# A change to a kernel

A Trainium2 kernel in Tile. Each change is traced through the code before it is run; then its result is given, and at the end why.

## The inputs

From the reference program:

~~~python
D_MODEL = 1024
BATCH = 1
SEQ = 128
DEPTH = 1
DEC_BATCH = 1
DEC_SEQ = 1024
PAST_LEN = 128
GRID_W = 64
HEAD_DIM = 64
WIDTH_A = D_MODEL // 2
N_HEADS_A = WIDTH_A // HEAD_DIM
WIN_R = 8
WIN_C = 16
WIDTH_B = D_MODEL // 4
N_GROUPS_B = 4
GROUP_B = WIDTH_B // N_GROUPS_B
WIDTH_C = D_MODEL // 4
POOL_WINDOWS = (2, 4, 8, 16)
GROUP_C = WIDTH_C // len(POOL_WINDOWS)
Q_BLOCK = 128
EPS = 1e-6
NEG_INF = -1e30
BASE_W = 4 * WIDTH_A + 2 * WIDTH_B + 2 * WIDTH_C
IN_WIDTH = BASE_W + 3 * D_MODEL
SPLIT_POINTS = (WIDTH_A, 2 * WIDTH_A, 3 * WIDTH_A, 4 * WIDTH_A,
                4 * WIDTH_A + WIDTH_B, 4 * WIDTH_A + 2 * WIDTH_B,
                4 * WIDTH_A + 2 * WIDTH_B + WIDTH_C, BASE_W,
                BASE_W + D_MODEL, BASE_W + 2 * D_MODEL)
kernel_name = 'hybrid_natten_fnet_pool_diffusion_step'
_drawn_inputs = setup_inputs
def setup_inputs(seed: int = 0) -> dict:
    key = jax.random.key(seed)
    ks = jax.random.split(key, 20)
    def nrm(k, shape, s):
        return jax.random.normal(k, shape, jnp.float32) * s
    return {
        'x_prompt': nrm(ks[0], (BATCH, SEQ, D_MODEL), 1.0),
        'x_sample': nrm(ks[1], (DEC_BATCH, DEC_SEQ, D_MODEL), 1.0),
        'cache_k': nrm(ks[2], (DEC_BATCH, DEPTH, N_HEADS_A, PAST_LEN, HEAD_DIM), 1.0),
        'cache_v': nrm(ks[3], (DEC_BATCH, DEPTH, N_HEADS_A, PAST_LEN, HEAD_DIM), 1.0),
        'c': nrm(ks[4], (DEC_BATCH, D_MODEL), 1.0),
        'c_ctx': nrm(ks[5], (D_MODEL,), 1.0),
        'norm_g': 1.0 + nrm(ks[6], (DEPTH, D_MODEL), 0.02),
        'w_ada': nrm(ks[7], (DEPTH, D_MODEL, 3 * D_MODEL), 0.5 * D_MODEL ** -0.5),
        'b_ada': nrm(ks[8], (DEPTH, 3 * D_MODEL), 0.01),
        'w_in': nrm(ks[9], (DEPTH, D_MODEL, IN_WIDTH), D_MODEL ** -0.5),
        'q_norm_g': 1.0 + nrm(ks[10], (DEPTH, HEAD_DIM), 0.02),
        'k_norm_g': 1.0 + nrm(ks[11], (DEPTH, HEAD_DIM), 0.02),
        'rpb': nrm(ks[12], (DEPTH, N_HEADS_A, 2 * WIN_R - 1, 2 * WIN_C - 1), 0.1),
        'w_fnet': nrm(ks[13], (DEPTH, WIDTH_B, WIDTH_B), WIDTH_B ** -0.5),
        'w_pool': nrm(ks[14], (DEPTH, len(POOL_WINDOWS), GROUP_C, GROUP_C), GROUP_C ** -0.5),
        'pool_scale': 1.0 + nrm(ks[15], (DEPTH, WIDTH_C), 0.02),
        'p_a': nrm(ks[16], (DEPTH, WIDTH_A, D_MODEL), WIDTH_A ** -0.5),
        'p_b': nrm(ks[17], (DEPTH, WIDTH_B, D_MODEL), WIDTH_B ** -0.5),
        'p_c': nrm(ks[18], (DEPTH, WIDTH_C, D_MODEL), WIDTH_C ** -0.5),
        'w_o': nrm(ks[19], (DEPTH, D_MODEL, D_MODEL), D_MODEL ** -0.5),
    }
def setup_inputs(seed=0):
    import zlib
    import numpy as np
    out = dict(_drawn_inputs(seed))
    spreads = {}
    factors = {'cache_k': 8.0,
     'cache_v': 7.521,
     'norm_g': 2.832,
     'b_ada': 4.419,
     'q_norm_g': 8.0,
     'k_norm_g': 2.739,
     'rpb': 8.0,
     'pool_scale': 8.0}
    for name, (base, spread) in spreads.items():
        noise = np.random.default_rng([zlib.crc32(name.encode()), seed]).standard_normal(out[name].shape)
        drawn = base * np.exp(spread * noise) if base else spread * noise
        out[name] = __import__('jax').numpy.asarray(drawn.astype(out[name].dtype))
    for name, factor in factors.items():
        out[name] = (out[name] * factor).astype(out[name].dtype)
    return out
~~~

## The kernel

This version passes the check below. Parts that the changes do not touch are left out, as marked.

~~~python
from contextlib import ExitStack
import ml_dtypes
import numpy as np
import concourse.bass as bass
import concourse.tile as tile
from concourse import mybir
from concourse.masks import make_identity
from concourse._compat import with_exitstack
F32 = mybir.dt.float32
F32R = mybir.dt.float32r
F16 = mybir.dt.float16
BF16 = mybir.dt.bfloat16
# ... lines 13 to 16 left out
P = 128
D = 1024
KT = 8
NS = 1024
NT = 1152
CH = 384
# ... lines 23 to 27 left out
UW = 1184
UOFF = (8, 8 + 1024 + 16)
WU = 768
NR = 6
NWA = 6
@with_exitstack
def mixer_layer(ctx: ExitStack, tc: tile.TileContext, xs, xp, smalls, qgrow, kgrow, bgate, wss, wgate, w1, w3, pw, wo,
# ... lines 35 to 37 left out
    V, S, G, T = nc.vector, nc.scalar, nc.gpsimd, nc.tensor
    pers = ctx.enter_context(tc.tile_pool(name="pers", bufs=1))
    wctx = ctx.enter_context(ExitStack())
    wp = wctx.enter_context(tc.tile_pool(name="wp", bufs=1))
    pctx = ctx.enter_context(ExitStack())
    dr = ctx.enter_context(tc.tile_pool(name="dr", bufs=1, space=bass.MemoryType.DRAM))
    BANKS = {}
    psum = {}
    def banks(name, **counts):
        pctx.close()
# ... lines 48 to 58 stand in the diff
        V.tensor_copy(hi[:, :n], raw[:, :n])
        V.tensor_tensor(lo[:, :n], raw[:, :n], hi[:, :n].bitcast(F32), op=ALU.subtract)
        return hi, lo
# ... lines 62 to 71 left out
        V.tensor_scalar(x.bitcast(I32), x.bitcast(I32), 0x7F800000, None, op0=ALU.bitwise_and)
# ... lines 73 to 87 left out
        S.activation(hi, raw, AF.Copy, scale=sc_[:, 0:1])
        V.scalar_tensor_tensor(lo, raw, sc_[:, 0:1], hi, op0=ALU.mult, op1=ALU.subtract)
    def prep(pieces, name):
        unit = {"w": []}
        raws = []
        for i, src in enumerate(pieces):
            n = src.shape[-1]
            raw = wp.tile([P, WU], F32, tag="wr", name=f"wr_{name}{i}", bufs=NR)
# ... lines 96 to 112 left out
        for i, raw in enumerate(raws):
# ... lines 114 to 119 left out
    def prep_pair(p):
        return prep([w1[p, i] for i in range(4)], f"q{p}")
    def prep_m(m, name):
        return prep([w3[m][:, 0:512], w3[m][:, 512:1024]], name)
    def run(g, n=99):
        r = None
        for _ in range(n):
            x = next(g, None)
            if x is None:
                break
            r = x
        return r
# ... lines 132 to 159 left out
    with tc.tile_pool(name="hp", bufs=1, side="right") as hp:
        hh, hl = [], []
        for i in range(2):
            hh.append(hp.tile([P, 4, NT], F16, name=f"hh{i}"))
            hl.append(hp.tile([P, 4, NT], F16, name=f"hl{i}"))
        def hk(z, k, a):
            return z[k // 4][:, k % 4, a]
        def m_step(pt, wu, c, k):
            a = slice(c * CH, (c + 1) * CH)
# ... lines 169 to 191 stand in the diff
            for k in range(KT):
                m_step(pt, wus, c, k)
        with tc.tile_pool(name="qkv", bufs=1) as qkv:
            def p1_mm(pt, t, wu, k, first, last):
                a = slice(t * P, (t + 1) * P)
# ... lines 197 to 199 left out
            def new_pair(p, wu):
                inv = wu["inv"]
                g = qkv.tile([P, 4, 64], F32, tag="grow", name=f"grow{p}", bufs=2)
                gs4 = qkv.tile([P, 4], F32, tag="gs4", name=f"gs4{p}", bufs=2)
                for i, (row, sc_) in enumerate(((qgb, qs_), (kgb, ks_))):
                    V.tensor_scalar(gs4[:, 2 * i:2 * i + 2], sc_[:, 2 * p:2 * p + 2], inv, None, op0=ALU.mult)
                    V.tensor_tensor(g[:, 2 * i:2 * i + 2], row.unsqueeze(1).to_broadcast([P, 2, 64]),
                                    gs4[:, 2 * i:2 * i + 2].unsqueeze(2).to_broadcast([P, 2, 64]), op=ALU.mult)
                f = qkv.tile([P, 4], F32, tag="vf", name=f"vf{p}", bufs=3)
                i8, sv, un, scv = (f[:, i:i + 1] for i in range(4))
                V.tensor_scalar(i8, inv, 0.125, None, op0=ALU.mult)
                V.tensor_tensor(sv, vrec[:, p:p + 1], inv, op=ALU.mult)
                V.tensor_tensor(sv, sv, svb, op=ALU.min)
                pow2(sv)
                V.reciprocal(un, sv)
                V.tensor_tensor(un, un, inv, op=ALU.mult)
                V.reciprocal(scv, un)
                v16 = qkv.tile([P, 9, 2, 2, 64], F16, tag="v16", name=f"v16{p}", bufs=2)
                return {"p": p, "g": g, "inv": inv, "i8": i8, "sv": sv, "un": un, "scv": scv, "v": v16, "toks": {},
                        "v16": v16.rearrange("p t h c d -> p t (h c d)")}
            steps = {"n": 0, "todo": {}, "pool": 0}
            def later(d, f, *a):
                steps["todo"].setdefault(steps["n"] + max(1, d), []).append((f, a))
            def tick():
                steps["n"] += 1
                for f, a in steps["todo"].pop(steps["n"], ()):
                    f(*a)
            def p1_done(c, t, pt, wait):
# ... lines 228 to 254 left out
                def first_part():
                    S.copy(t16[:, :, 0], tkv)
                def second_part():
                    V.tensor_tensor(t16[:, :, 1], tkv, t16[:, :, 0], op=ALU.subtract)
                    c["toks"][t] = t16
                n = steps["n"]
# ... lines 261 to 268 stand in the diff
                    pt = bank(tags.get(t, "p1"), f"p1_{p}_{t}")
                    for k in range(KT):
                        p1_mm(pt, t, wu, k, k == 0, k == KT - 1)
                        tick()
                        if k == KT - 1:
                            p1_done(c, t, pt, wait)
                        yield
            man = ExitStack()
            man.enter_context(tc.manual_schedule())
            with tc.tile_pool(name="st", bufs=1) as st:
                sm = st.tile([44, P], F32, name="sm")
# ... lines 280 to 303 left out
                def xnorms(ts):
                    ss = xss[ts] = st.tile([P, 4], F32, tag="xss", name=f"xss{ts[0]}", bufs=2)
                    n = len(ts)
                    for i, t in enumerate(ts):
                        sq = st.tile([P, D], BF16, tag="xsq", name=f"xsq{t}", bufs=1)
                        S.activation(sq, xt[t], AF.Square, scale=1.0 / 32, accum_out=ss[:, i:i + 1])
                    G.tensor_scalar(ss[:, :n], ss[:, :n], EPS, None, op0=ALU.add)
                    G.tensor_tensor(ss[:, :n], ss[:, :n], mhalf[:, :n], op=ALU.pow)
                def xscale(ts):
# ... lines 313 to 319 stand in the diff
                    n = len(ts) * P
                    for k in range(KT):
                        pt = bank(("s", "pt", "s")[k % 3], f"xt{k}_{ts[0]}")
                        for i, t in enumerate(ts):
# ... lines 324 to 470 left out
                wu0 = wu = run(prep0, 2)
                make_h(0)
                inverse_of(wu["sc"])
                c0 = None
                pts = [bank(ebank[t], f"p1_0_{t}") for t in range(early)]
                for k in range(6):
# ... lines 477 to 491 left out
                    if k == 5:
                        make_h(7)
                        c0 = new_pair(0, wu)
                for t in range(early):
                    for k in (6, 7):
                        p1_mm(pts[t], t, wu, k, False, k == KT - 1)
                        tick()
# ... lines 499 to 504 stand in the diff
                    p = c["p"]
                    g = at.tile([P, 1008], F32, tag="gt", name=f"gt{p}_{hd}", bufs=3)
                    src = bass.AP(tensor=rpbp.tensor, offset=(2 * p + hd) * 23 * 63,
# ... lines 508 to 520 left out
                def cached_k(c, hd):
# ... lines 522 to 533 left out
                def cached_v(c):
# ... lines 535 to 556 left out
                def group_k(c, g):
# ... lines 558 to 570 left out
                def setup_prompt(c):
# ... lines 572 to 577 left out
                    zb = at.tile([P, 2, P], F16, tag="pqb", name=f"pqb{p}", bufs=2)
                    swapped(zb, z[:, 2:4])
                    c["pq"] = z, zb
                def windows(c):
                    for w in range(4):
                        t_ = at.tile([P, 4, 256], F16, tag="vw", name=f"vw{c['p']}_{w}", bufs=6)
                        for i in range(4):
                            r0 = (i % 2) * 64 + KC0[w]
                            nc.sync.dma_start(t_[i * 32:(i + 1) * 32], c["v16"][r0:r0 + 32, i // 2:8:2, :])
                        c["vw"].append(t_)
# ... lines 588 to 594 stand in the diff
                        m = mk[:, rb * 3 + ct]
                        c0 = GC0[ct]
                        if rb == 0:
                            G.memset(b[:, 12:16, :], 0.0)
                            G.tensor_tensor(b[:, 0:12, :], m, g(4, 16), op=ALU.subtract)
# ... lines 600 to 605 left out
                def stage_a(it):
                    p, hd, rb, cb = it["p"], it["hd"], it["rb"], it["cb"]
# ... lines 608 to 611 left out
                    if rb == 2:
                        z, zb = c["pq"]
# ... lines 614 to 626 left out
                    V.tensor_tensor_reduce(out=sn, in0=pS, in1=bt.rearrange("p a b -> p (a b)"), op0=ALU.add,
                                           op1=ALU.min, scale=1.0, scalar=3e38, accum_out=mn)
                    vx = [c["vw"][cb][:, g, hs2] for g in range(4)]
                    vcx = c["vc"][:, CROT[cb], hs2]
                    it.update(sn=sn, mn=mn, n=512, vl=[vx[0], vx[1], vx[2], vcx] if rb == 0 else [vx[1], vx[2], vcx, vx[3]])
# ... lines 632 to 642 stand in the diff
                    for j in range(n // P):
                        T.transpose(pt[:, j * P:(j + 1) * P], it["e"][:, j * P:(j + 1) * P], ident)
                    pts = it["pts"] = at.tile([P, 2, 512], F16, tag="pts", name=f"pts{tag}", bufs=2)
                    S.copy(pts[:, 0, :n], pt[:, :n])
                def stage_c2(it):
                    n, pts = it["n"], it["pts"]
                    V.tensor_tensor(pts[:, 1, :n], it["pt"][:, :n], pts[:, 0, :n], op=ALU.subtract)
                def stage_d(it):
                    tag, n, c = it["tag"], it["n"], it["c"]
# ... lines 652 to 658 stand in the diff
                    pairs = ((0, 0), (0, 1), (1, 0))
                    for j in range(nk):
# ... lines 661 to 667 stand in the diff
                    p, hd, rb, cb = it["p"], it["hd"], it["rb"], it["cb"]
                    if hd == 1:
                        py = bank("po", f"py{it['tag']}")
                        T.transpose(py[:, :P], c["yt"][rb, cb], ident)
                        if rb == 2:
                            S.copy(c["yT"][:, NS:], py[:, :P])
                        else:
                            dst = c["yT"][:, rb * 512:(rb + 1) * 512].rearrange("p (r b c) -> p b r c", r=8, b=4)[:, cb]
# ... lines 676 to 700 stand in the diff
                NI = len(ORDER)
                items = [dict(p=p, hd=hd, rb=rb, cb=cb, tag=f"{p}_{hd}_{rb}_{cb}", last=(i == NI - 1))
                         for p in range(4) for i, (hd, rb, cb) in enumerate(ORDER)]
                pairs = [c0, None, None, None]
                BIASES = []
                for hd, rb, cb in ORDER:
                    if rb < 2 and (hd, rb, CTYPE[cb]) not in BIASES:
# ... lines 708 to 768 stand in the diff
                            yield
                ch = chain()
                def fill(n):
# ... lines 772 to 784 stand in the diff
                            load_bias(pairs[it["p"] + 1], 1)
                        it["c"] = pairs[it["p"]]
# ... lines 787 to 794 stand in the diff
                    if 0 <= j < len(items):
                        stage_c(items[j])
                    if 0 <= j - 1 < len(items):
# ... lines 798 to 814 stand in the diff
                for i in ids:
                    th[i] = pool.tile([P, NT], F32R, name=f"{pre}th{i}")
                    tl[i] = pool.tile([P, NT], F32R, name=f"{pre}tl{i}")
            def silu_chunk(pz, dst, wu):
                S.activation(dst, pz[:, :CH], AF.Sigmoid, scale=wu["inv"])
                V.scalar_tensor_tensor(dst, pz[:, :CH], wu["inv"], dst, op0=ALU.mult, op1=ALU.mult)
            def gate_chunk(zs, y, dh, dl, a):
                V.tensor_tensor(zs, zs, y[:, a], op=ALU.mult)
                S.copy(dh[:, a], zs)
                G.tensor_tensor(dl[:, a], zs, dh[:, a].bitcast(F32), op=ALU.subtract)
            t_tiles(bctx.enter_context(tc.tile_pool(name="tc", bufs=1, side="right", **TW)), (2, 3))
            with ExitStack() as cctx:
                bo = cctx.enter_context(tc.tile_pool(name="bo", bufs=1, **TW))
                ictx = cctx.enter_context(ExitStack())
                bp = ictx.enter_context(tc.tile_pool(name="bp", bufs=1, **TW))
                zb = [0]
                def z_chunk(zs, i, name, c):
                    pz = bank("p1" if zb[0] % 2 == 0 else "s", f"{name}_{c}")
                    zb[0] += 1
                    if c == 0:
                        m_ahead(i, -1)
                    m_chunk(pz, munits[i], c)
                    m_ahead(i, c)
                    silu_chunk(pz, zs[:, c * CH:(c + 1) * CH], munits[i])
                def new_zs(name):
                    return bo.tile([P, NT], F32, tag="zs", name=f"zs{name}", bufs=3)
                def two(pool, src, shape, name, tag, lo_eng=V):
                    hi = pool.tile(shape, F32R, tag=tag + "h", name=name + "h", bufs=1)
                    lo = pool.tile(shape, F32R, tag=tag + "l", name=name + "l", bufs=1)
# ... lines 844 to 849 stand in the diff
                    if i < 2:
                        G.memset(u[:, 0:8], 0.0)
                        G.memset(u[:, 1032:1048], 0.0)
                        G.memset(u[:, 1176:1184], 0.0)
# ... lines 854 to 868 stand in the diff
                    u = us[i]
                    s2 = bp.tile([P, UW], F32, tag="pl", name=f"s2_{i}", bufs=3)
                    e.memset(s2[:, 0:1], 0.0)
                    e.tensor_tensor(s2[:, 1:UW], u[:, 0:UW - 1], u[:, 1:UW], op=ALU.add)
                    s4 = bp.tile([P, UW], F32, tag="pl", name=f"s4_{i}", bufs=3)
# ... lines 874 to 878 left out
                    s8 = bp.tile([P, UW], F32, tag="pl", name=f"s8_{i}", bufs=3)
                    e.tensor_tensor(s8[:, 4:UW - 4], s4[:, 2:UW - 6], s4[:, 6:UW - 2], op=ALU.add)
                    s16 = bp.tile([P, UW], F32, tag="pl", name=f"s16_{i}", bufs=3)
# ... lines 882 to 896 left out
                def pool_out(i, dh, dl, zs):
                    y = bo.tile([P, NT], F32, tag="u", name=f"yc{i}", bufs=4)
                    for c in range(3):
                        a = slice(c * CH, (c + 1) * CH)
                        pt = bank("pt", f"yc{i}_{c}")
# ... lines 902 to 917 stand in the diff
                    pt = bank("pt", f"W{ct}")
                    T.matmul(pt[:, 0:256], dch[:, 0], wf[:, ct], start=True, stop=True)
                    T.matmul(pt[:, 256:512], dch[:, 1], wf[:, ct], start=True, stop=True)
                    S.copy(Wh[:, ct], pt)
                    V.tensor_tensor(Wl[:, ct], pt, Wh[:, ct].bitcast(F32), op=ALU.subtract)
# ... lines 923 to 926 left out
                for ct in range(2):
                    u = us[2 + ct]
                    v = u[:, 8:1032]
                    V.tensor_tensor(ue[:, ct, 1:512], v[:, 1:512], v[:, 513:1024][:, ::-1], op=ALU.add)
                    S.copy(ue[:, ct, 0:513:512], v[:, 0:513:512])
                    V.tensor_tensor(uo[:, ct, 1:512], v[:, 1:512], v[:, 513:1024][:, ::-1], op=ALU.subtract)
# ... lines 933 to 943 stand in the diff
                HALVES = dict(oe=(2, 256, dse, 256), ee=(3, 0, dce, 258), oo=(2, 256, dso, 256), eo=(2, 0, dco, 256))
                def fold(name):
# ... lines 946 to 993 left out
                    return qs
                zbs = [new_zs("b0"), new_zs("b1")]
# ... lines 996 to 1002 stand in the diff
                next_z()
                a_ = over_channels("oe", *f_)
# ... lines 1005 to 1036 left out
                for jt in range(2):
# ... lines 1038 to 1042 left out
                    S.copy(yb[jt][:, NS:NT], pt[:, :P])
                ictx.close()
                t_tiles(bctx.enter_context(tc.tile_pool(name="tb", bufs=1, side="right", **TW)), (0, 1))
                for c in range(3):
# ... lines 1047 to 1052 stand in the diff
                    a = slice(c * CH, (c + 1) * CH)
                    pt = bank(("p1", "s", "pt")[c], f"pp{br}{m}_{c}")
                    for i, k in enumerate(ks):
                        u, o = pu[i]
                        b = slice(o, o + P)
                        mm3(pt[:, :CH], u[0][:, b], u[1][:, b], th[k][:, a], tl[k][:, a], i == 0, i == len(ks) - 1)
                    e = pool.tile([P, CH], F32, tag="pe", name=f"pe{br}{m}_{c}", bufs=bufs)
# ... lines 1060 to 1070 stand in the diff
                G.memset(ones, 1.0)
                brow = gp.tile([1, D], F32, name="brow")
                nc.sync.dma_start(brow, bgate)
                wgs = {}
                def load_wg(m):
                    wgs[m] = gp.tile([P, D], F32, tag="wg", name=f"wg{m}", bufs=3)
                    nc.sync.dma_start(wgs[m], wgate[m])
                def add_wg(m):
                    for c in range(2):
                        if m == 0:
                            V.tensor_scalar(acc[c], wgs[m], sil[:, 0, c:c + 1], None, op0=ALU.mult)
                        else:
                            V.scalar_tensor_tensor(acc[c], wgs[m], sil[:, m, c:c + 1], acc[c], op0=ALU.mult, op1=ALU.add)
                def gate_rows(c, n):
                    a = slice(n * 512, (n + 1) * 512)
                    pt = bank("po", f"gb{c}{n}")
                    T.matmul(pt, ones, acc[c][:, a], start=True, stop=True)
# ... lines 1088 to 1093 stand in the diff
                    br, c0 = (("c", 6), ("b", 4))[i]
# ... lines 1095 to 1123 stand in the diff
        G0 = {"a": 12, "b": 20, "c": 28}
        gunits = {}
        def gate_load(n):
            pr, bi = units[n]
            br = "cba"[bi]
            raws = []
            for i in (0, 1):
                raw = w2.tile([P, 1024], F32, tag="rw", name=f"rw_{br}{pr}{i}", bufs=6)
# ... lines 1132 to 1141 left out
        HN = NT // 2
        QN = HN // 2
        tctx = ctx.enter_context(ExitStack())
        tpool = tctx.enter_context(tc.tile_pool(name="tw", bufs=1, side="right", **TW))
# ... lines 1146 to 1169 stand in the diff
                    return tw[n_][0][:, k, a], tw[n_][1][:, k, a]
                i, j = {"11": (0, 0), "t1": (0, 1), "21": (1, 0), "22": (1, 1)}[n_]
                a = slice(j * HN + q * QN, j * HN + (q + 1) * QN)
                return hh[i][:, k, a], hl[i][:, k, a]
            with tc.tile_pool(name="tt", bufs=1, **TW) as tt:
# ... lines 1175 to 1201 left out
                for m in range(8):
                    u = load_unit(pw[m][:, 0:512], 512, f"pa{m}")
                    p_products("a", m, [(u, i * P) for i in range(4)], range(4), tt, 2)
                    combos(m // 2, m % 2)
                    if m in (0, 2):
                        gate_load(m // 2)
                    if m == 4:
# ... lines 1209 to 1215 stand in the diff
        m_d = dr.tile([8, P, NT], F32, name="m_d")
        fe = ctx.enter_context(tc.tile_pool(name="fe", bufs=1, **TW))
        TB = (0, 512, 1152)
        mh, ml = [fe.tile([P, KT, 512], F32R, name="mh0"), None], [fe.tile([P, KT, 512], F32R, name="ml0"), None]
        wo_ = {}
        def wo_unit(n, k, pool, bufs):
            hi = pool.tile([P, 512], F32R, tag="woh", name=f"woh{n}{k}", bufs=bufs)
            lo = pool.tile([P, 512], F32R, tag="wol", name=f"wol{n}{k}", bufs=bufs)
            raw = gx.tile([P, 512], F32, tag="wor", name=f"wor{n}{k}", bufs=4)
# ... lines 1225 to 1231 left out
        def weights_gen(n):
            pr, bi = units[n]
            br = "cba"[bi]
# ... lines 1235 to 1334 left out
    with tc.tile_pool(name="fo", bufs=1, side="right", **TW) as fo:
# ... lines 1336 to 1338 left out
        def m_load(m):
            parts = []
            if m < 6:
                src = gx.tile([P, HN + 64], F32, tag="mr", name=f"mr{m}", bufs=2)
                nc.sync.dma_start(src, m_d[m][:, 512:NT])
                m_split(m, 1, src, slice(0, HN + 64), slice(0, HN + 64))
            else:
                m_split(m, 1, last_m[m - 6, 0], slice(512, HN), slice(0, HN - 512))
                m_split(m, 1, last_m[m - 6, 1], slice(0, HN), slice(HN - 512, NT - 512))
# ... lines 1348 to 1376 left out
    for rb in range(2):
        for ct, cb in ((0, 0), (1, 1), (2, 3)):
# ... lines 1379 to 1391 left out
    th = 2 * np.pi * np.outer(c, c).astype(f8) / 64
    dch = np.zeros((P, 2, P), f8)
    for b in range(2):
        s = slice(b * 64, b * 64 + 64)
        dch[s, 0, s] = np.cos(th)
        dch[s, 1, s] = np.sin(th)
# ... lines 1398 to 1477 left out
~~~

## The check

Each version is built for the chip and then run in the instruction-level simulator with its race detector on. The run must end, and the outputs must be finite and agree with the reference within bounds. A version can fail by a data race, a semaphore race, a deadlock, NaN or inf, wrong values, a read of memory that it has not written, or a refusal by the build. The simulator fills memory that was never written with NaN and refuses most reads of bytes that still belong to an earlier tile. Tile gives a tile its slot at its first write; tiles of one tag take their slots in the order in which the code first writes them, while other ready work may be reordered; a deadlock over slots is found when the kernel is built.

## Change 1, to the kernel above

~~~diff
--- before.py
+++ after.py
@@ -48,11 +48,11 @@
         psum["pool"] = pctx.enter_context(tc.tile_pool(name=name, bufs=1, space=bass.MemoryType.PSUM, reuse_waits="tile"))
         BANKS.clear()
         BANKS.update(counts)
-    banks("psa", p1=3, s=2, pt=1, po=2)
+    banks("psa", p1=3, s=1, pt=2, po=2)
     def bank(tag, name, shape=(P, 512), dt=F32):
         return psum["pool"].tile(list(shape), dt, tag=tag, name=name, bufs=BANKS[tag])
     def load_unit(src, n, name):
-        raw = wp.tile([P, WU], F32, tag="wr", name=f"or_{name}", bufs=NR)
+        raw = olp.tile([P, 512], F32, tag="or", name=f"or_{name}", bufs=4)
         nc.sync.dma_start(raw[:, :n], src)
         hi = olp.tile([P, 512], F32R, tag="oh", name=f"oh_{name}", bufs=3)
         lo = olp.tile([P, 512], F32R, tag="ol", name=f"ol_{name}", bufs=3)
@@ -169,23 +169,14 @@
             hi, lo = wu["w"][k // 4]
             b = slice((k % 4) * P, (k % 4) * P + P)
             mm3(pt[:, :CH], hi[:, b], lo[:, b], hk(hh, k, a), hk(hl, k, a), k == 0, k == KT - 1)
-        MORDER = (8, 9, 4, 5, 10, 11, 6, 7, 0, 1, 2, 3)
+        MORDER = (0, 1, 2, 8, 9, 4, 5, 3, 10, 11, 6, 7)
         munits = {}
-        def m_load(i):
-            if i < len(MORDER):
-                munits[i] = prep_m(MORDER[i], f"m{i}")
-                run(munits[i], 1)
         def m_ahead(i, c):
-            if c == -1 and i + 2 < 9:
-                m_load(i + 2)
-            if c == -1 and i == 8:
-                m_load(10)
-            if c == -1 and i > 8:
-                m_load(i + 2)
-            if i + 1 < len(MORDER) and c < 2 and not (c == -1 and i == 8):
-                g = munits[i + 1]
-                n = {-1: 2, 0: 3 + 2 * (i == 8), 1: 9}[c]
-                r = run(g, n)
+            if c == -1 and i + 2 < len(MORDER):
+                munits[i + 2] = prep_m(MORDER[i + 2], f"m{i + 2}")
+                run(munits[i + 2], 1)
+            if i + 1 < len(MORDER) and c < 2:
+                r = run(munits[i + 1], {-1: 2, 0: 3, 1: 9}[c])
                 if c == 1:
                     munits[i + 1] = r
         def m_chunk(pt, wus, c):
@@ -261,8 +252,8 @@
                 steps["pool"] = at = max(n + wait, steps["pool"] + wait // 2 + 1)
                 later(1, roots)
                 later(at - n, normed)
-                later(at - n + 1, first_part)
-                later(at - n + 2, second_part)
+                later(at - n + 2, first_part)
+                later(at - n + 4, second_part)
             def p1_tiles(c, tiles, wu, tags, wait):
                 p = c["p"]
                 for t in tiles:
@@ -313,7 +304,7 @@
                     for i, t in enumerate(ts):
                         V.tensor_scalar(xt[t], xt[t], xss[ts][:, i:i + 1], None, op0=ALU.mult)
                 early = 5
-                ebank = ["p1", "p1", "p1", "s", "s"]
+                ebank = ["p1", "p1", "p1", "s", "pt"]
                 XG = ((0, 1, 2), (3, 4, 5), (6, 7, 8))
                 xT = st.tile([P, KT, NT], F32, name="xT")
                 def x_group(ts):
@@ -499,6 +490,7 @@
                     p1_done(c0, t, pts[t], 8)
             yT_d = dr.tile([4, P, NT], F32, name="yT_d")
             u_d = dr.tile([4, P, NT], F32, name="u_d")
+            za_d = dr.tile([4, P, NT], F32, name="za_d")
             with tc.tile_pool(name="at", bufs=1, reuse_waits="tile") as at:
                 mk = at.tile([P, 6, 12, 32], BF16, name="mk")
                 def load_bias(c, hd):
@@ -588,7 +580,7 @@
                 def bias_tile(c, p, hd, rb, ct):
                     key = (hd, rb, ct)
                     if key not in c["bias"]:
-                        b = at.tile([P, 16, 32], F32, tag="bias", name=f"bias{p}_{hd}_{rb}_{ct}", bufs=3)
+                        b = at.tile([P, 16, 32], F32, tag="bias", name=f"bias{p}_{hd}_{rb}_{ct}", bufs=4)
                         gf = c["gt"][hd].rearrange("p (s c) -> p s c", c=63)
                         def g(a, b):
                             return gf[:, 16 - b:16 - a, 16 - c0:48 - c0][:, ::-1, ::-1]
@@ -632,11 +624,9 @@
                 def stage_b(it):
                     tag, n = it["tag"], it["n"]
                     e = it["sn"] if n == 512 else at.tile([P, 512], F32, tag="sn", name=f"e{tag}", bufs=3)
-                    sm_ = at.tile([P, 1], F32, tag="sm", name=f"sm{tag}", bufs=3)
+                    sm_ = at.tile([P, 1], F32, tag="sm", name=f"sm{tag}", bufs=4)
                     S.activation(e[:, :n], it["sn"], AF.Exp, bias=it["mn"], scale=-1.0, accum_out=sm_)
-                    ri = at.tile([P, 1], F32, tag="ri", name=f"ri{tag}", bufs=4)
-                    V.reciprocal(ri, sm_)
-                    it.update(e=e, ri=ri)
+                    it.update(e=e, sum=sm_)
                 def stage_c(it):
                     tag, n = it["tag"], it["n"]
                     pt = it["pt"] = bank("pt", f"pt{tag}")
@@ -652,7 +642,7 @@
                     p, hd, rb, cb = it["p"], it["hd"], it["rb"], it["cb"]
                     key = (rb, cb)
                     if key not in c["yt"]:
-                        c["yt"][key] = at.tile([P, P], F32, tag="yt", name=f"yt{p}_{rb}_{cb}", bufs=6)
+                        c["yt"][key] = at.tile([P, P], F32, tag="yt", name=f"yt{p}_{rb}_{cb}", bufs=5)
                     yt = c["yt"][key]
                     po = bank("po", f"po{tag}")
                     nk = n // P
@@ -661,7 +651,9 @@
                         for i, (a, c_) in enumerate(pairs):
                             T.matmul(po[:, :64], it["pts"][:, a, j * P:(j + 1) * P], it["vl"][j][:, c_ * 64:(c_ + 1) * 64],
                                      start=(j == 0 and i == 0), stop=(j == nk - 1 and i == 2))
-                    V.tensor_scalar(yt[:, hd * 64:hd * 64 + 64], po[:, :64], it["ri"], c["un"],
+                    ri = at.tile([P, 1], F32, tag="ri", name=f"ri{tag}", bufs=2)
+                    V.reciprocal(ri, it["sum"])
+                    V.tensor_scalar(yt[:, hd * 64:hd * 64 + 64], po[:, :64], ri, c["un"],
                                     op0=ALU.mult, op1=ALU.mult)
                 def stage_e(it):
                     c = it["c"]
@@ -676,25 +668,17 @@
                             S.copy(dst, py[:, :P].rearrange("p (r c) -> p r c", c=16))
                     if it["last"]:
                         nc.sync.dma_start(yT_d[p], c["yT"])
-                def u_tiles():
-                    for i in range(4):
-                        for c in range(3):
-                            pt = bank("p1", f"u{i}_{c}")
-                            for k in range(KT):
-                                m_step(pt, munits[i], c, k)
-                                tick()
-                                n = c * KT + k
-                                if n == 0:
-                                    m_load(i + 2)
-                                if n in (2, 4, 8, 10, 13, 15, 18):
-                                    r = run(munits[i + 1], 1)
-                                    if n == 18:
-                                        munits[i + 1] = r
-                                if k == KT - 1:
-                                    ut = qkv.tile([P, CH], F32, tag="ut", name=f"ut{i}_{c}", bufs=2)
-                                    S.activation(ut, pt[:, :CH], AF.Copy, scale=munits[i]["inv"])
-                                    nc.sync.dma_start(u_d[i][:, c * CH:(c + 1) * CH], ut)
-                                yield
+                def m_tile(i, dst):
+                    for c in range(3):
+                        pt = bank("p1", f"m{i}_{c}")
+                        for k in range(KT):
+                            m_step(pt, munits[i], c, k)
+                            tick()
+                            if k == KT - 1:
+                                ut = qkv.tile([P, CH], F32, tag="ut", name=f"ut{i}_{c}", bufs=2)
+                                S.activation(ut, pt[:, :CH], AF.Copy, scale=munits[i]["inv"])
+                                later(2, nc.sync.dma_start, dst[:, c * CH:(c + 1) * CH], ut)
+                            yield
                 ORDER = [(0, 2, 0), (1, 2, 0), (0, 0, 0), (0, 1, 0), (1, 0, 0), (1, 1, 0),
                          (0, 0, 1), (0, 0, 2), (0, 1, 1), (0, 1, 2), (1, 0, 1), (1, 0, 2), (1, 1, 1), (1, 1, 2),
                          (0, 0, 3), (0, 1, 3), (1, 0, 3), (1, 1, 3)]
@@ -708,61 +692,74 @@
                         BIASES.append((hd, rb, CTYPE[cb]))
                 first_use = [min(i for i, (hd, rb, cb) in enumerate(ORDER) if rb < 2 and (hd, rb, CTYPE[cb]) == b) for b in BIASES]
                 bias_at = {p * NI + f: (p, b) for p in range(4) for f, b in zip(first_use, BIASES)}
-                nextw = {}
-                def next_load():
-                    p = nextw["p"]
-                    nextw["g"] = prep_pair(p) if p < 4 else prep_m(MORDER[0], "m0")
-                    run(nextw["g"], 1)
-                def next_step():
-                    r = run(nextw["g"], 1)
-                    if r is not None:
-                        nextw["wu"] = r
+                SEGS = [("p", 0), ("p", 1), ("m", 0), ("p", 2), ("m", 1), ("p", 3), ("m", 2)] + [("m", i) for i in range(3, 8)]
+                MDST = [za_d[0], za_d[1], za_d[2], u_d[0], u_d[1], u_d[2], u_d[3], za_d[3]]
+                wunits = {("p", 0): wu0}
+                def unit_load(key):
+                    kind, i = key
+                    wunits[key] = prep_pair(i) if kind == "p" else prep_m(MORDER[i], f"m{i}")
+                    run(wunits[key], 1)
+                    if kind == "m":
+                        munits[i] = wunits[key]
+                def unit_step(key, last):
+                    r = run(wunits[key], 1)
+                    if last:
+                        wunits[key] = r
+                        if key[0] == "m":
+                            munits[key[1]] = r
                 def chain():
-                    for p in range(5):
+                    for s_, (kind, i) in enumerate(SEGS):
                         ev = {}
                         def at_(n, f, *a):
                             ev.setdefault(n, []).append((f, a))
-                        nextw["p"] = p + 1
-                        if p == 0:
-                            c, wu = c0, wu0
-                            next_load()
+                        ahead = SEGS[s_ + 1:s_ + 3] + [("m", 8), ("m", 9)]
+                        if s_ == 0:
+                            unit_load(ahead[0])
+                        at_(1, unit_load, ahead[1])
+                        n_st = 11 if ahead[0][0] == "p" else 7
+                        if s_ == 0:
+                            when = [2 * n for n in range(2, 13)]
+                        elif kind == "p":
+                            when = [34 + 5 * n for n in range(n_st)]
+                        elif n_st == 11:
+                            when = [2 + 2 * n - n // 8 for n in range(n_st)]
+                        else:
+                            when = [2, 4, 8, 10, 13, 16, 19]
+                        for n in when:
+                            at_(n, unit_step, ahead[0], n == when[-1])
+                        if kind == "p" and i == 0:
+                            c = c0
                             nc.sync.dma_start(mk, masks.rearrange("p (a b c) -> p a b c", a=6, b=12))
                             pair_loads(c)
                             load_bias(c, 1)
-                            for n in range(2, 13):
-                                at_(2 * n, next_step)
                             at_(10, cached_k, c, 0)
                             at_(12, cached_k, c, 1)
                             at_(14, cached_v, c)
-                            at_(19, group_q, c, 0)
-                            at_(22, group_k, c, 0)
-                            at_(28, setup_prompt, c)
-                            gen = p1_tiles(c, (8, 5, 6, 7), wu, {8: "pt", 5: "po", 6: "p1", 7: "p1"}, 8)
-                        elif p < 4:
-                            wu = nextw["wu"]
-                            c = pairs[p] = new_pair(p, wu)
+                            at_(21, group_q, c, 0)
+                            at_(24, group_k, c, 0)
+                            at_(30, setup_prompt, c)
+                            gen = p1_tiles(c, (8, 5, 6, 7), wu0, {8: "pt", 5: "po", 6: "p1", 7: "p1"}, 8)
+                        elif kind == "p":
+                            c = pairs[i] = new_pair(i, wunits[kind, i])
                             at_(10, pair_loads, c)
-                            at_(18, next_load)
-                            at_(20, setup_prompt, c)
-                            at_(24, cached_k, c, 0)
-                            at_(27, cached_k, c, 1)
-                            at_(29, cached_v, c)
-                            for n in (32, 34, 36, 38) + (42, 44, 47) + (50, 54, 58, 62) if p < 3 else (34, 37, 42, 44, 47, 50, 54):
-                                at_(n, next_step)
-                            at_(52, group_q, c, 0)
-                            at_(56, group_k, c, 0)
-                            if p == 3:
-                                at_(60, m_load, 1)
-                            gen = p1_tiles(c, (8, 0, 1, 2, 3, 4, 5, 6, 7), wu, {}, 6)
+                            at_(22, setup_prompt, c)
+                            at_(26, cached_k, c, 0)
+                            at_(29, cached_k, c, 1)
+                            at_(31, cached_v, c)
+                            at_(55, group_q, c, 0)
+                            at_(58, group_k, c, 0)
+                            if i == 1:
+                                at_(18, group_q, c0, 1)
+                                at_(21, group_k, c0, 1)
+                                at_(23, windows, c0)
+                            gen = p1_tiles(c, (8, 0, 1, 2, 3, 4, 5, 6, 7), wunits[kind, i], {}, 6)
                         else:
-                            munits[0] = nextw["wu"]
-                            gen = u_tiles()
-                        if p > 0:
-                            b = pairs[p - 1]
-                            at_(4, windows, b)
-                            d = 6 if p == 1 else 0
-                            at_(11 + d, group_q, b, 1)
-                            at_(14 + d, group_k, b, 1)
+                            b = c
+                            if i < 3:
+                                at_(13, group_q, b, 1)
+                                at_(16, group_k, b, 1)
+                                at_(19, windows, b)
+                            gen = m_tile(i, MDST[i])
                         for n, _ in enumerate(gen):
                             for f, a in ev.get(n, ()):
                                 f(*a)
@@ -772,13 +769,14 @@
                     for _ in range(n):
                         next(ch, None)
                 fill(32 + 21)
-                LEAD = 17
-                done, want = 21.0, 21.0
+                done, want = 0.0, 0.0
                 for j in range(-2, len(items) + 2):
                     it = j + 2
-                    want += (72 - 21) / (LEAD - 1) if it < LEAD - 1 else (312 - 72) / (len(items) + 4 - LEAD + 1)
+                    want += (440 - 53) / (len(items) + 4)
                     q = int(want - done + 1e-6)
                     done += q
+                    if 0 <= j + 1 < len(items):
+                        stage_b(items[j + 1])
                     if it < len(items):
                         it = items[it]
                         if (j + 2) % NI == NI - 1 and it["p"] < 3:
@@ -787,8 +785,6 @@
                         if "yT" not in it["c"]:
                             it["c"]["yT"] = at.tile([P, NT], F32, tag="yT", name=f"yT{it['p']}", bufs=1)
                         stage_a(it)
-                    if 0 <= j + 1 < len(items):
-                        stage_b(items[j + 1])
                     fill(min(1, q))
                     if 0 <= j - 2 < len(items):
                         stage_e(items[j - 2])
@@ -798,17 +794,15 @@
                         stage_d(items[j - 1])
                     if 0 <= j < len(items):
                         stage_c2(items[j])
-                    if j + 3 in bias_at:
-                        p, b = bias_at[j + 3]
+                    if j + 4 in bias_at:
+                        p, b = bias_at[j + 4]
                         bias_tile(pairs[p], p, *b)
                     fill(q - 1)
                 for _ in ch:
                     pass
             man.close()
         banks("psb", p1=2, s=2, pt=2, po=2)
-        olp = wctx.enter_context(tc.tile_pool(name="olp", bufs=1, reuse_waits="tile"))
         TW = dict(reuse_waits="tile")
-        yctx = ctx.enter_context(ExitStack())
         with ExitStack() as bctx:
             th, tl = [None] * 4, [None] * 4
             def t_tiles(pool, ids, pre=""):
@@ -844,6 +838,20 @@
                     S.copy(hi, src)
                     lo_eng.tensor_tensor(lo, src, hi.bitcast(F32), op=ALU.subtract)
                     return hi, lo
+                pwt = bp.tile([P, 2], F32, name="pwt")
+                nc.sync.dma_start(pwt, poolw)
+                ped = bp.tile([P, 2, 2, 8], F32, name="ped")
+                nc.sync.dma_start(ped, pooledge.rearrange("p (a b c) -> p a b c", a=2, b=2))
+                wpb = bp.tile([P, 2, P], F32, name="wpb")
+                G.memset(wpb, 0.0)
+                for g in range(4):
+                    r = slice((g % 2) * 64, (g % 2) * 64 + 64)
+                    nc.sync.dma_start(wpb[r, g // 2, r], wpool[g])
+                cw = bp.tile([P, UW], F32, tag="pl", name="cw", bufs=3)
+                dch = cw[:, 0:256].rearrange("p (a b) -> p a b", a=2)
+                nc.sync.dma_start(dch, dftch.rearrange("p (a b) -> p a b", a=2))
+                wf = cw[:, 256:768].rearrange("p (a j) -> p a j", a=2)
+                nc.sync.dma_start(wf, wfnet.rearrange("(a p) j -> p a j", p=P))
                 us = []
                 for i, name in enumerate(("c0", "c1", "b0", "b1")):
                     u = bo.tile([P, UW], F32, tag="u", name=f"u{name}", bufs=4)
@@ -854,15 +862,6 @@
                     nc.sync.dma_start(u[:, 8:1032], u_d[i][:, 0:NS])
                     nc.sync.dma_start(u[:, UOFF[1]:UOFF[1] + P], u_d[i][:, NS:NT])
                     us.append(u)
-                pwt = bp.tile([P, 2], F32, name="pwt")
-                nc.sync.dma_start(pwt, poolw)
-                ped = bp.tile([P, 2, 2, 8], F32, name="ped")
-                nc.sync.dma_start(ped, pooledge.rearrange("p (a b c) -> p a b c", a=2, b=2))
-                wpb = bp.tile([P, 2, P], F32, name="wpb")
-                G.memset(wpb, 0.0)
-                for g in range(4):
-                    r = slice((g % 2) * 64, (g % 2) * 64 + 64)
-                    nc.sync.dma_start(wpb[r, g // 2, r], wpool[g])
                 wph, wpl = two(bp, wpb, [P, 2, P], "wp", "wpb")
                 def pool_sums(i):
                     e = V
@@ -902,16 +901,11 @@
                         mm3(pt[:, :CH], wph[:, i], wpl[:, i], dh[:, a], dl[:, a], True, True)
                         S.activation(y[:, a], pt[:, :CH], AF.Copy, scale=col[:, 40 + i:41 + i])
                         gate_chunk(zs[:, a], y, th[2 + i], tl[2 + i], a)
-                cw = bp.tile([P, UW], F32, tag="pl", name="cw", bufs=3)
-                dch = cw[:, 0:256].rearrange("p (a b) -> p a b", a=2)
-                nc.sync.dma_start(dch, dftch.rearrange("p (a b) -> p a b", a=2))
-                wf = cw[:, 256:768].rearrange("p (a j) -> p a j", a=2)
-                nc.sync.dma_start(wf, wfnet.rearrange("(a p) j -> p a j", p=P))
                 f0 = pool_sums(0)
                 d0 = pool_diff(0, f0)
                 zc0 = new_zs("c0")
                 for c in range(3):
-                    z_chunk(zc0, 4, "zc0", c)
+                    z_chunk(zc0, 8, "zc0", c)
                 Wh = bo.tile([P, 2, 512], F32R, name="Wh")
                 Wl = bo.tile([P, 2, 512], F32R, name="Wl")
                 for ct in range(2):
@@ -933,11 +927,11 @@
                     S.copy(uph[:, ct], u[:, UOFF[1]:UOFF[1] + P])
                     V.tensor_tensor(upl[:, ct], u[:, UOFF[1]:UOFF[1] + P], uph[:, ct].bitcast(F32), op=ALU.subtract)
                 zc1 = new_zs("c1")
-                z_chunk(zc1, 5, "zc1", 0)
+                for c in (0, 1):
+                    z_chunk(zc1, 9, "zc1", c)
                 pool_out(0, *d0, zc0)
                 f1 = pool_sums(1)
-                for c in (1, 2):
-                    z_chunk(zc1, 5, "zc1", c)
+                z_chunk(zc1, 9, "zc1", 2)
                 pool_out(1, *pool_diff(1, f1), zc1)
                 ictx.close()
                 bf = ictx.enter_context(tc.tile_pool(name="bf", bufs=1, **TW))
@@ -996,7 +990,7 @@
                 zq = []
                 def next_z():
                     i, c = divmod(len(zq), 3)
-                    z_chunk(zbs[i], 6 + i, f"zb{i}", c)
+                    z_chunk(zbs[i], 10 + i, f"zb{i}", c)
                     zq.append(0)
                 yb = [bo.tile([P, UW], F32, tag="u", name=f"yb{i}", bufs=4) for i in range(2)]
                 f_ = fold("oe")
@@ -1047,6 +1041,11 @@
                     for i in range(2):
                         a = slice(c * CH, (c + 1) * CH)
                         gate_chunk(zbs[i][:, a], yb[i], th[i], tl[i], a)
+            wctx.close()
+            actx = ctx.enter_context(ExitStack())
+            tp = actx.enter_context(tc.tile_pool(name="ta", bufs=1, **TW))
+            olp = actx.enter_context(tc.tile_pool(name="olp", bufs=1, **TW))
+            ta = ([tp.tile([P, NT], F32R, name=f"ath{i}") for i in range(4)], [tp.tile([P, NT], F32R, name=f"atl{i}") for i in range(4)])
             pp_d = {br: dr.tile([8, P, NT], F32, name=f"pp_{br}") for br in "abc"}
             def p_products(br, m, pu, ks, pool, bufs):
                 for c in range(3):
@@ -1060,11 +1059,6 @@
                     S.copy(e, pt[:, :CH])
                     nc.sync.dma_start(pp_d[br][m][:, a], e)
             g_d = dr.tile([2, D], F32, name="g_d")
-            ya = yctx.enter_context(tc.tile_pool(name="ya", bufs=1, **TW))
-            yas = {}
-            def ya_load(i):
-                yas[i] = ya.tile([P, NT], F32, tag="y", name=f"ya{i}", bufs=2)
-                nc.sync.dma_start(yas[i], yT_d[i])
             with tc.tile_pool(name="gp", bufs=1, **TW) as gp:
                 acc = [gp.tile([P, D], F32, name=f"acc{c}") for c in range(2)]
                 ones = gp.tile([P, P], F32, name="ones")
@@ -1088,6 +1082,18 @@
                     gr = gp.tile([1, 512], F32, tag="gr", name=f"gr{c}{n}", bufs=1)
                     V.tensor_tensor(gr, pt[0:1, :], brow[:, a], op=ALU.add)
                     nc.sync.dma_start(g_d[c:c + 1, a], gr)
+                yas = {}
+                def a_load(i):
+                    yas[i] = [gp.tile([P, NT], F32, tag="y", name=f"ya{i}", bufs=2), gp.tile([P, NT], F32, tag="z", name=f"za{i}", bufs=2)]
+                    nc.sync.dma_start(yas[i][0], yT_d[i])
+                    nc.sync.dma_start(yas[i][1], za_d[i])
+                def a_gate(i, c):
+                    y, z = yas[i]
+                    a = slice(c * CH, (c + 1) * CH)
+                    sg = gp.tile([P, CH], F32, tag="sg", name=f"sga{i}_{c}", bufs=2)
+                    S.activation(sg, z[:, a], AF.Sigmoid)
+                    V.tensor_tensor(z[:, a], z[:, a], sg, op=ALU.mult)
+                    gate_chunk(z[:, a], y, ta[0][i], ta[1][i], a)
                 pus = {}
                 def load_pu(j):
                     m, i = divmod(j, 2)
@@ -1095,29 +1101,28 @@
                     pus[j] = load_unit(pw[m][:, c0 * P:(c0 + 2) * P], 256, f"p{br}{m}")
                 load_pu(0)
                 load_pu(1)
-                load_wg(0)
-                load_wg(1)
+                a_load(0)
+                for m in range(3):
+                    load_wg(m)
                 for j in range(16):
                     m, i = divmod(j, 2)
                     br, ks = (("c", (2, 3)), ("b", (0, 1)))[i]
                     if j + 2 < 16:
                         load_pu(j + 2)
                     u = pus.pop(j)
-                    if i == 0 and m + 2 < 8:
-                        load_wg(m + 2)
-                    p_products(br, m, [(u, 0), (u, P)], ks, gp, 4)
-                    if j < 14 and j % 2 == 1:
-                        add_wg(j // 2)
-                    if j == 12:
-                        add_wg(7)
-                    if j == 13:
-                        ya_load(0)
+                    p_products(br, m, [(u, 0), (u, P)], ks, gp, 6)
+                    if j % 3 == 0 and j // 3 + 1 < 4:
+                        a_load(j // 3 + 1)
+                    if 2 <= j < 14:
+                        a_gate(*divmod(j - 2, 3))
+                    n = j // 2 if j % 2 == 1 and j < 14 else 7 if j == 12 else None
+                    if n is not None:
+                        add_wg(n)
+                        if n + 3 < 8:
+                            load_wg(n + 3)
                     if j >= 14:
                         for n in range(2):
                             gate_rows(j - 14, n)
-                    if j == 14:
-                        ya_load(1)
-                        m_load(9)
         w2ctx = ctx.enter_context(ExitStack())
         w2 = w2ctx.enter_context(tc.tile_pool(name="w2", bufs=1, side="right", **TW))
         units = [(pr, bi) for pr in range(4) for bi in range(3)]
@@ -1146,24 +1151,8 @@
         tw = {}
         for n_ in ("t2", "t3", "t4"):
             tw[n_] = (tpool.tile([P, 4, HN], F16, name=f"{n_}h"), tpool.tile([P, 4, HN], F16, name=f"{n_}l"))
-        with tc.tile_pool(name="ta", bufs=1, side="right", **TW) as tp:
-            t_tiles(tp, range(4), "a")
-            if True:
-                for i in range(4):
-                    y = yas[i]
-                    if i in (1, 2):
-                        ya_load(i + 1)
-                    for c in range(3):
-                        a = slice(c * CH, (c + 1) * CH)
-                        pz = bank("p1" if c % 2 == 0 else "s", f"za{i}_{c}")
-                        if c == 0:
-                            m_ahead(8 + i, -1)
-                        m_chunk(pz, munits[8 + i], c)
-                        m_ahead(8 + i, c)
-                        sg = ya.tile([P, CH], F32, tag="sg", name=f"sga{i}_{c}", bufs=2)
-                        silu_chunk(pz, sg, munits[8 + i])
-                        gate_chunk(sg, y, th[i], tl[i], a)
-            yctx.close()
+        th, tl = ta
+        if True:
             def operand(n_, k, q):
                 if n_ in tw:
                     a = slice(q * QN, (q + 1) * QN)
@@ -1209,7 +1198,7 @@
                         gate_squares(0)
                     if m == 5:
                         gate_scale(0, bank("po", "pg0")[:, :2])
-        wctx.close()
+        actx.close()
         pctx.close()
         px = ctx.enter_context(tc.tile_pool(name="px", bufs=1, space=bass.MemoryType.PSUM, **TW))
         gx = ctx.enter_context(tc.tile_pool(name="gx", bufs=1, **TW))
~~~

### Trace

1. Hunks in order.
- `banks`: s 2→1, pt 1→2; sum 3+1+2+2 = 8 banks.
- `load_unit`: raw from `olp`, tag `or`, 4 bufs.
- `MORDER`, `m_ahead`: new order; `m_load` is gone.
- Later delays for `first_part`, `second_part`.
- `ebank`: fifth tile moves to `pt`.
- `za_d`: new DRAM tile [4,P,NT].
- `bias` bufs 3→4, `sm` 3→4, `yt` 6→5, `ri` moved to `stage_d` with bufs 2.
- `u_tiles` becomes `m_tile` with a delayed DMA; new `SEGS`, `MDST`, `chain`, fill rates; `stage_b` moves before `stage_a`.
- Pool constants load earlier; z units renumbered 8..11.
- `wctx` closes early; `ta` and `olp` open in `actx`; the a gate moves into the products loop and reads `za_d`.

2. PSUM. Does `early = 5` fit? Tiles use p1 three times, s once, pt once: 5 tiles on 5 banks. `x_group` rotates s, pt, s with one s bank, so it serialises on readers earlier in the code. Tile supplies the waits for slot reuse; the total of 8 banks fits.

3. Unit generators. `m` units formerly took 1 load step plus 7 steps, pairs 1 plus 11. New `n_st` is 7 or 11, and `when` has that many entries: s_=0 gives 4..24 of 32 yields; kind p gives 34..64 of 72; m before a pair gives 2..21 of 24; otherwise 2..19. Each final entry stores the result, as the 7th step did in the old `u_tiles`.

4. Raw slots, `wr` with 6 bufs. s_=0: p1 (4) plus m0 (2) = 6, p0 already being consumed. s_=1: m0 (2) plus p2 (4) = 6, p1 converted by yield 24 of s_=0. s_=2: p2 (4) plus m1 (2), m0 converted by yield 64. The count never exceeds 6. The tags of the split weights and of `inv` sit in left-out lines, so their depth cannot be counted.

5. Last segments. s_=10: `ahead` = m7, m8. s_=11: `ahead` = m8, m9; m8 finishes at yield 19. `z_chunk(zc0, 8, ...)` then uses `munits[8]`, loads 10 and steps 9 by 2, 3 and up to 9. i=9 loads 11, and i=10, 11 load nothing. All names exist.

6. Pair timing. Total yields are 32 + 3·72 + 8·24 = 440; 53 precede the item loop, and 387/76 ≈ 5.09 follow per trip. `windows(c0)` runs at 32+23 = 55, just after the 53; item 2 is staged near 63. p1 is complete near 104+19 = 123, while item 18 is at about 145. p2 is complete near 219 against item 36 at 236; p3 near 315 against item 54 at 328. `c` in an m segment is still the preceding pair, so m0, m1, m2 serve p1, p2, p3. Each pair is ready before its items.

7. Attention slots. `sm` is written for j+1 and last read in `stage_d` of j-1: three live, four slots. `yt`: items 6 to 9 open four keys, closed by item 13; `stage_d(14)` runs at j=15 after `stage_e(13)`. Five suffice. `ri` is written and read inside one stage. `bias` gets one more slot for one more item of lead; the earliest bias of p1 is at index 20, hence j=16, when item 18 is current and its `pair_loads` was issued before the item loop.

8. `m_tile` output. The old code called `nc.sync.dma_start(u_d[i]...)` at once. The new line is `later(2, nc.sync.dma_start, dst[...], ut)`. `later` files the call at `steps["n"] + max(1, d)`, and only `tick()` pops it. Who ticks after each chunk?
- m0, c=0: filed after the 8th tick, due at the 10th; chunk c=1 ticks there. Issued; `ut` has two slots and the next is written 8 ticks on.
- m0, c=2: the next segment p2 ticks through `p1_tiles`. Issued.
- m7, c=2: `tick()` runs for k=7, making n = N, then the DMA is filed at N+2. The generator yields and ends, and `SEGS` has no further entry.

9. Does something tick later? After the item loop come `for _ in ch: pass`, `man.close()` and `banks("psb", ...)`, all printed and adjacent. `z_chunk` goes through `m_chunk`, whose body is `m_step(pt, wus, c, k)`; `m_step` is only `mm3` and slices. Nothing there ticks or drains `steps["todo"]`. `tick` is local to the qkv block, and its other calls, the early-tile loop and `p1_tiles`, precede this point. The entry at N+2 is never popped, so no DMA is created for it.

10. Which bytes? `MDST[7]` is `za_d[3]`, so `za_d[3][:, 768:1152]` is never written. Its reader: at j=6, `j // 3 + 1 < 4` gives `a_load(3)`, whose `nc.sync.dma_start(yas[i][1], za_d[i])` reads all NT columns. `a_gate(3, 2)` at j = 13 then applies Sigmoid to columns 768..1151 and sends the product to `ta`. No other line fills these bytes. `MORDER[7]` is 3, so the chunk is the fourth a-gate row.

11. Remaining places. `wctx.close()` follows the end of `bctx`; printed later code takes raw tiles from `olp`, `w2` or `gx`. `olp` is bound before the first printed `load_unit` call. `th, tl = ta` precedes `p_products("a", ...)`. `cw` is first written before the first `pool_sums` and read for `W` after it: `pl` has 3 slots and `pool_sums` allocates up to four `pl` tiles, s2, s4, s8, s16. With `cw` as the first of the three, the sums have two slots until `W` is computed. s2, s4 take them; s8, if it is reached before `W`, needs a slot, and s2's can be free only if its last reader is done.

12. Is step 11 a deadlock? Lines 874 to 878 and 882 to 896 are left out, and `pool_diff` may hold its own buffers; s2's last reader is probably there. Before the change `cw` was also written ahead of `f0 = pool_sums(0)`, with the same allocations and reads following. The `pl` first-write order, `cw` ahead of the sums, is unchanged, so the move likely alters no slot assignment.

13. Weighing. The missing DMA for `za_d[3][:, 768:1152]` is certain on every schedule, because it is a matter of trace-time Python. The read in `a_load(3)` meets DRAM never written; its NaN would otherwise spread to the outputs. The hidden depth of the `inv` tag is a lesser doubt. The forecast is a read of unwritten memory.

Verdict before the run: it reads memory that it has not written, or goes out of bounds (chance of passing: 4 in 100).

### Result

The version produced NaN or inf.

~~~text
NonfiniteError: za_d_739 has 49152 nan elements, 33.33333333333333%
~~~

## Trying a fix

Step 10 names the bytes: 49152 is 128 × 384, columns 768 to 1151 of `za_d[3]`, and 33.33% is their share of the [128, 1152] row. The store of step 8 stays queued; the repair drains `steps["todo"]` before `man.close()`, keeping the delay.

~~~diff
--- before.py
+++ after.py
@@ -801,4 +801,6 @@
                 for _ in ch:
                     pass
+                while steps["todo"]:
+                    tick()
             man.close()
         banks("psb", p1=2, s=2, pt=2, po=2)
~~~

Two further ticks reach the last entry, so the final `ut` is stored inside its pool's scope. Every entry is filed ahead of `steps["n"]`, so the loop ends. No tile or slot is added. The build already succeeded, and the run reached the read of `za_d`; the remaining risk lies in the later a gate, the products and their values, which the NaN may have hidden. Chance of passing: 88 in 100.

The patched version passed the check.

The run confirms that draining the list cures the fault: the missing store is now created, with `ut` still open, and the tick delay stays. It gives up no part of the change. No other printed deferred store is left without a tick. The remaining hunks were tested only together, and the patched version was not run on a chip.

## Why change 1 failed

The deciding rule comes from the kernel's own code: a call filed with `later` exists only if some `tick()` reaches its count, so the last segment needs ticks after it. The passing kernel's `u_tiles` was protected because it called `nc.sync.dma_start` at once. A chip would be harmed too: the a gate would use leftover DRAM bytes for a third of `za_d[3]`.

The trace in hindsight. The cause was right, but the kind of failure forecast was not: the result is NaN, reported as a nonfinite value. Steps 8 to 10 decided it, and they hold. Step 13 describes the fault rightly, but its last words, "The forecast is a read of unwritten memory", name another class than the one the check reported. Step 11 is false where it says that `wctx.close()` follows the end of `bctx`: by its indentation the line stands inside `with ExitStack() as bctx:`, after `cctx` has ended. The failure does not turn on it.

Step 4 left the depth of the split-weight and `inv` tags open, and step 12 guessed at left-out lines for the last reader of s2. The patched version keeps both and passes, which settles them for the simulator.

To carry over. When a direct call becomes one deferred through a tick-driven list, check the last iteration of the last generator: some tick must still reach the filed count. For unwritten DRAM here, expect the report to be NaN.
